# A change to a kernel

A Trainium2 kernel in raw Bass. Each change is traced through the code before it is run; then its result is given, and at the end why.

## The inputs

From the reference program:

~~~python
D_MODEL = 1024
BATCH = 1
SEQ = 512
DEPTH = 2
DEC_BATCH = 1
DEC_SEQ = 512
PAST_LEN = 128
GRID_W = 64
EPS = 1e-6
MLA_HEADS = 8
QK_NOPE = 64
QK_ROPE = 32
V_DIM = 64
Q_LORA = 256
KV_LORA = 256
ROPE_THETA = 10000.0
ATTN_BLOCK = 128
MLA_WIDTH = MLA_HEADS * V_DIM
NA_HEADS = 8
NA_DIM = 64
NA_WIN_H = 8
NA_WIN_W = 16
NA_WIDTH = NA_HEADS * NA_DIM
MIX0_WIDTH = MLA_WIDTH + NA_WIDTH
IN0_SIZES = (Q_LORA, KV_LORA, QK_ROPE, NA_WIDTH, NA_WIDTH, NA_WIDTH, MIX0_WIDTH)
IN0_WIDTH = sum(IN0_SIZES)
ML_HEADS = 4
ML_INNER = 2 * D_MODEL
ML_DIM = ML_INNER // ML_HEADS
ML_CONV = 5
QKV_BLOCK = 4
QKV_NB = ML_INNER // QKV_BLOCK
ML_CHUNK = 128
N_EVEN = (DEPTH + 1) // 2
N_ODD = DEPTH // 2
kernel_name = 'hybrid_mla_natten_mlstm_encoder'
~~~

The reference program's inputs, by name, type and shape:

~~~text
x_prompt: float32 [1, 512, 1024]
x_sample: float32 [1, 512, 1024]
c_prompt: float32 [1, 1024]
c_sample: float32 [1, 1024]
g_norm: float32 [2, 1024]
w_ada: float32 [2, 1024, 3072]
b_ada: float32 [2, 3072]
g_final: float32 [1024]
w_in0: float32 [1, 1024, 3104]
g_qlat: float32 [1, 256]
g_kvlat: float32 [1, 256]
w_uq: float32 [1, 256, 768]
w_ukv: float32 [1, 256, 1024]
na_rpb: float32 [1, 8, 15, 31]
w_out0: float32 [1, 1024, 1024]
w_in1: float32 [1, 1024, 4096]
conv_w: float32 [1, 5, 2048]
conv_b: float32 [1, 2048]
w_q: float32 [1, 512, 4, 4]
w_k: float32 [1, 512, 4, 4]
w_v: float32 [1, 512, 4, 4]
w_gate: float32 [1, 6144, 16]
b_gate: float32 [1, 16]
g_mh: float32 [1, 2048]
skip: float32 [1, 2048]
w_out1: float32 [1, 2048, 1024]
~~~

## The kernel

This version passes the check below. Parts that the changes do not touch are left out, as marked.

~~~python
from collections import namedtuple
import concourse.bass as bass
from concourse import mybir
F32 = mybir.dt.float32
F32R = mybir.dt.float32r
ALU = mybir.AluOpType
ACT = mybir.ActivationFunctionType
AX = mybir.AxisListType
P = 128
D = 1024
T = 512
G = 2
DC = D // P
# ... lines 14 to 24 left out
IC = INNER // P
# ... lines 26 to 33 left out
VA = dict(c=(0, 16), gn=(16, 32), bada=(32, 80), gfin=(80, 88), gq=(88, 90), gkv=(90, 92), convb=(92, 108))
# ... lines 35 to 37 left out
for _n, _w in (("ident", P), ("blk", 32), ("ones", P), ("mf", 1), ("mb", 1), ("eps", 1), ("one", 1), ("mhalf", 1), ("pad", 3),
# ... lines 39 to 46 left out
N_ZEARLY = 3
B_ZEARLY, B_XM, B_Z, B_OUT1 = 33, 33 + N_ZEARLY, 49, 65
B_END = 81
SLOTS = 3
PAIRS = 2
PER_GROUP = dict(
    a_act=4, a_dve=4, b_act=10, b_full=13, b_kn=4, b_kn_act=4, b_kpe=1, b_kpes=7, b_qr=4, b_qr_act=4, b_rs=1, b_kt=1, b_t0=2, b_t1=3, b_v=4, b_vf=4, blk_done=81,
    c_exp=24, c_max=24, c_nrm=24, c_pa=24, c_pd=24, c_pv=24, c_ri=24, c_s=24, c_t=48, d_hi=8, d_o=8, d_tmp=8, e_conv=80, e_xc=16,
    e_xm=16, f_colc=2, f_dve=9, f_pe=3, f_row=4, f_sc=4, fin_ms=1, fin_rs=1, fin_y=8, g_Am=8, g_D=56, g_P=32, g_Pn=16,
    g_ab=128, g_ar=16, g_dve=80, g_fac=32, g_hn=16, g_kf=16, g_kh=16, g_kk=16, g_mv=16, g_num=16, g_ph=16, g_pt=16, g_rs=16,
    g_s=16, g_skx=16, g_t=16, g_tr=16, g_u=16, g_v=16, g_vf=16, g_vh=16, g_xh=16, g_xs=16, h_hi=16, h_lo=16, h_scaled=16,
    kr_done=1, lat_ln=2, lat_ms=2, lat_ready=4, lat_rstd=2, lat_sq=4, ln_done=1, ms_full=2, naqk_hi=8, naqk_lo=8, nav_full=4, nav_out=4,
    nx_add=7, nx_ln=1, nx_ms=1, nx_sq=8, rstd_done=2, sg_done=8, sg_in0=64, sg_in1=64, sg_out0=64, sg_out1=64, shl=0,
    sq_added=14, sq_done=16, t2_band=8, t2_in0=48, t2_in1=48, t2_in2=32, t2_out=128, t2_raw0=64, t2_raw1=64, up_hi=8, up_lo=8, u_hi=16, u_lo=16, u_z=16,
# ... lines 61 to 70 stand in the diff
    sg_kept = nc.dram_tensor("sg_kept", (DC, P, T), F32, kind="Internal").ap()
    x_kept = nc.dram_tensor("x_kept", (P, DC * T), F32, kind="Internal").ap()
    t2_masked = nc.dram_tensor("t2_masked", (HEADS, P, T), F32, kind="Internal").ap()
    sems = {}
    def sem(name):
        if name not in sems:
            sems[name] = nc.alloc_semaphore(name)
        return sems[name]
# ... lines 79 to 81 left out
    def take(n, at=None):
# ... lines 83 to 89 left out
    def take_r(name, n, at=None):
# ... lines 91 to 96 left out
    def cst(name, rows=P):
        a, b = CONST[name]
        return const[0:rows, a:b]
    ident = cst("ident")
    vecA, vecB = take(P), take(P)
    mod = take(2 * 24 * G).rearrange("p (l c g) -> p l c g", l=2, g=G)
    scl = take(2 * DC * G).rearrange("p (l c g) -> p l c g", l=2, g=G)
    siluc = take(DC * G)
    bif = take(2)
    shl = take_r("shl", 2 * G * DC).rearrange("p (k s) -> p k s", s=2 * G)
    zb = take(N_ZEARLY * G)
# ... lines 108 to 111 left out
    xT = chunks(take(DC * T), T)
# ... lines 113 to 116 left out
    whi = take_r("w_hi", PAIRS * DC * P).rearrange("p (s k n) -> p s k n", s=PAIRS, k=DC)
    wlo = take_r("w_lo", PAIRS * DC * P).rearrange("p (s k n) -> p s k n", s=PAIRS, k=DC)
# ... lines 119 to 121 left out
    acc = take(T)
    LAYER = free[0]
# ... lines 124 to 181 left out
    y_rstd = take(T, at=V0)
# ... lines 183 to 199 left out
    sq1 = chunks(take(2 * T, at=L1), T)
    u_H = pair("u_h", LAYER, LAYER + IC * T, n=IC)
# ... lines 202 to 221 left out
    PS = [nc.alloc_psum_tensor(f"ps{n}", [P, 2 * T], F32) for n in range(4)]
    def ps(n):
        return PS[n // 2][:, n % 2 * T:n % 2 * T + T]
    def ps2(n):
        return PS[n][:, :]
    def va(name, n=0):
        return vecA[:, VA[name][0] + n:VA[name][0] + n + 1]
# ... lines 229 to 234 stand in the diff
    TURN_BANK = (5, 6, 6)
    MOD_SET = 7
    N_AT = 4
    groups = []
    def ada_part(p, k, q, n):
        col = 2 * DC * p + 4 * q
        l, c = divmod(col, 3 * DC)
# ... lines 242 to 247 left out
    def ada_step(pe, p, k, parts):
        for q in range(4):
            if p:
                pe.wait_ge(sem(f"ada_in{q // 2}"), 16 * (DC * (p - 1) + k + 1))
            last = pe.matmul(ps(ADA_BANK[p])[32 * q:32 * q + G], siluc[:, G * k:G * k + G], parts[q],
# ... lines 253 to 264 left out
    def ada_add(dve, p):
        dve.wait_ge(sem("ada_T"), p + 1)
        lo = VA["bada"][0] + 2 * DC * p
        o = mod.rearrange("p l c g -> p (l c) g")[:, 2 * DC * p:2 * DC * (p + 1)].rearrange("p (q n) g -> p q n g", q=4)
        src = ps(TURN_BANK[p]).rearrange("p (n q r) -> p q n r", n=4, q=4)[:, :, :, 0:G]
        bias = vecA[:, lo:lo + 2 * DC].rearrange("p (q n) -> p q n", q=4).unsqueeze(3).to_broadcast([P, 4, 4, G])
        dve.tensor_tensor(o, src, bias, ALU.add).then_inc(sem("mod_set"), 1)
        if p != 1:
# ... lines 273 to 275 left out
            for g in range(G):
                dve.scalar_tensor_tensor(scl[:, l, :, g], mod[:, l, DC:2 * DC, g], 1.0, vecA[:, at_gn:at_gn + DC], ALU.add, ALU.mult)\
# ... lines 278 to 281 left out
    def p_sync(sp):
# ... lines 283 to 285 left out
        for k in range(DC):
            if k == 1:
                sp.dma_start(xT, xs[0]).then_inc(sem("xT_in"), 16)
# ... lines 289 to 332 left out
    def p_scalar(act):
# ... lines 334 to 342 left out
        for c in range(DC):
            groups[0].act_h(act, 0, 0, h_A, which=(c,))
            if 2 <= c < 2 + IC - F_LATE:
# ... lines 346 to 348 left out
                act.activation(Gt[:, n], b[:, 0:P], ACT.Copy).then_inc(sem("p_kept"), 1)
                act.activation(BDv[:, n], b[:, P:2 * P], ACT.Copy).then_inc(sem("p_kept"), 1)
                act.activation(Weff[:, 2 * n:2 * n + 2, 0:16], b[:, 2 * P:2 * P + 32].rearrange("p (a n) -> p a n", a=2), ACT.Copy)\
                    .then_inc(sem("p_kept"), 1)
    def p_vector(dve):
# ... lines 354 to 359 left out
        def expand(c):
            for w in range(3):
                a = Araw[:, w, c, :].unsqueeze(1).to_broadcast([P, 32, 4])
                dve.tensor_tensor(X[:, w, c, :].rearrange("p (n i) -> p n i", i=4), a, blk, ALU.mult).then_inc(sem("p_X"), 1)
# ... lines 364 to 410 left out
    def group(g):
        def at(name, n):
            return PER_GROUP[name] * g + n
        def wait_split(pe, b):
            pe.wait_ge(sem("w_lo"), at("w_lo", b + 1))
        def act_split(act, b):
# ... lines 417 to 420 left out
            if n >= PAIRS:
                act.wait_ge(sem("blk_done"), n - PAIRS + 1)
            cols = slice(0, ROPE if b == B_KR else P)
            act.activation(whi[:, n % PAIRS, :, cols], wring[:, n % SLOTS, :, cols], ACT.Copy).then_inc(sem("w_hi"), 1)
        def dve_split(dve, b):
# ... lines 426 to 429 left out
            if b == B_KR:
                dve.tensor_tensor(whi[:, n % PAIRS, :, ROPE:2 * ROPE], wring[:, n % SLOTS, :, 0:ROPE],
                                  whi[:, n % PAIRS, :, 0:ROPE].bitcast(F32), ALU.subtract).then_inc(sem("w_lo"), 1)
# ... lines 433 to 435 left out
        def pair_of(b):
            return (B_END * g + b) % PAIRS
        def stream_weights(sp, consumed_to):
            while streamed[0] < min(B_END * g + consumed_to + PAIRS + SLOTS, B_END * G):
# ... lines 440 to 442 left out
                sp.dma_start(wring[:, n % SLOTS], blocks_in[n % B_END].rearrange("p (k n) -> p k n", k=DC)).then_inc(sem(f"w_in{n % SLOTS}"), 16)
                streamed[0] += 1
        def three(pe, o, stationary, moving, first, final):
            pe.matmul(o, stationary[0], moving[0], start=first, stop=False)
            pe.matmul(o, stationary[0], moving[1], start=False, stop=False)
            return pe.matmul(o, stationary[1], moving[0], start=False, stop=final)
        def pool_squares(pool, n, sqb):
            for c in range(DC - 1):
                pool.wait_ge(sem("sq_done"), at("sq_done", DC * (n - 1) + c + 1))
                if c == 0:
                    pool.tensor_copy(acc, sqb[:, 0]).then_inc(sem("sq_added"), 1)
                else:
                    pool.wait_ge(sem("sq_added"), at("sq_added", (DC - 1) * (n - 1) + c))
                    pool.tensor_tensor(acc, acc, sqb[:, c % 2], ALU.add).then_inc(sem("sq_added"), 1)
        def pe_mean_square(pe, n, bank, sqb):
            pe.wait_ge(sem("sq_added"), at("sq_added", (DC - 1) * n))
            pe.matmul(ps(bank), cst("ones"), acc, start=True, stop=False)
            pe.wait_ge(sem("sq_done"), at("sq_done", DC * n))
            pe.matmul(ps(bank), cst("ones"), sqb[:, (DC - 1) % 2], start=False, stop=True).then_inc(sem("ms_full"), 1)
        def dve_h(dve, n, l, h, src, splits={}, which=range(DC + 1)):
            for c in which:
# ... lines 464 to 470 left out
                if c >= 1:
                    k = c - 1
                    dve.wait_ge(sem("h_hi"), at("h_hi", DC * n + k + 1))
                    dve.scalar_tensor_tensor(h[1][:, k], htmp[:, k % 2], mod[:, l, k, g:g + 1], h[0][:, k].bitcast(F32),
                                             ALU.add, ALU.subtract).then_inc(sem("h_lo"), 1)
        def act_h(act, n, l, h, which=range(DC)):
            for c in which:
                act.wait_ge(sem("h_scaled"), at("h_scaled", DC * n + c + 1))
                act.activation(h[0][:, c], htmp[:, c % 2], ACT.Identity, bias=mod[:, l, c, g:g + 1]).then_inc(sem("h_hi"), 1)
        def pe_project_two(pe, b, outs, src, h_use):
            steps = [(e, k) for k in range(DC - 2) for e in range(2)] + [(0, DC - 2), (0, DC - 1), (1, DC - 2), (1, DC - 1)]
            for e, k in steps:
# ... lines 483 to 488 left out
                if k == DC - 1:
                    last.then_inc(sem("blk_done"), 1)
        def pe_project(pe, b, out_ap, src):
# ... lines 492 to 495 left out
            last.then_inc(sem("blk_done"), 1)
        def pe_project_narrow(pe, b, out_ap, src):
            wait_split(pe, b)
            for k in range(DC):
                for n in range(2):
                    last = pe.matmul(out_ap[0:2 * ROPE], whi[:, pair_of(b), k, 0:2 * ROPE], src[n][:, k],
                                     start=(k == 0 and n == 0), stop=(k == DC - 1 and n == 1))
            last.then_inc(sem("blk_done"), 1)
        def n_square(act, src, c):
            if c >= 2:
                act.wait_ge(sem("nx_add"), at("nx_add", c - 1))
            act.activation(nsq[:, c % 2], src[:, c], ACT.Square).then_inc(sem("nx_sq"), 1)
        def n_gpsimd(pool):
            for c in range(DC - 1):
# ... lines 510 to 512 left out
                else:
                    pool.wait_ge(sem("nx_add"), at("nx_add", c))
                    pool.tensor_tensor(nacc, nacc, nsq[:, c % 2], ALU.add).then_inc(sem("nx_add"), 1)
        def n_tensor(pe, bank):
            pe.wait_ge(sem("nx_add"), at("nx_add", DC - 1))
            pe.matmul(ps(bank), cst("ones"), nacc, start=True, stop=False)
            pe.wait_ge(sem("nx_sq"), at("nx_sq", DC))
            pe.matmul(ps(bank), cst("ones"), nsq[:, (DC - 1) % 2], start=False, stop=True).then_inc(sem("nx_ms"), 1)
        def n_rstd(act, bank):
            act.preload_act_table(ACT.Ln)
            act.wait_ge(sem("nx_ms"), at("nx_ms", 1))
            act.activation(rstd, ps(bank), ACT.Ln, bias=cst("eps"), scale=1.0 / D).then_inc(sem("nx_ln"), 1)
            act.wait_ge(sem("nx_ln"), at("nx_ln", 1))
            act.activation(rstd, rstd, ACT.Exp, scale=-0.5).then_inc(sem("rstd_done"), 1)
        def fin_tensor(pe, bank):
            pe.wait_ge(sem("sq_added"), at("sq_added", (DC - 1) * 2))
            pe.matmul(ps(bank), cst("ones"), acc, start=True, stop=False)
            pe.wait_ge(sem("sq_done"), at("sq_done", DC * 2))
            pe.matmul(ps(bank), cst("ones"), sq1[:, (DC - 1) % 2], start=False, stop=True).then_inc(sem("ms_full"), 1)
        def fin_rstd(act, bank):
            act.preload_act_table(ACT.Ln)
            act.wait_ge(sem("ms_full"), at("ms_full", 2))
            act.activation(y_rstd, ps(bank), ACT.Ln, bias=cst("eps"), scale=1.0 / D).then_inc(sem("fin_ms"), 1)
            act.wait_ge(sem("fin_ms"), at("fin_ms", 1))
            act.activation(y_rstd, y_rstd, ACT.Exp, scale=-0.5).then_inc(sem("fin_rs"), 1)
        def fin_scale(dve, j):
            dve.wait_ge(sem("fin_rs"), at("fin_rs", 1))
            dve.wait_ge(sem("x_gfin"), at("x_gfin", j + 1))
            dve.tensor_tensor(xT[:, j], xT[:, j], y_rstd, ALU.mult).then_inc(sem("fin_y"), 1)
# ... lines 542 to 547 stand in the diff
                sp.dma_start(uq, up_q).then_inc(sem("up_in"), 16)
                sp.dma_start(ukv, up_kv).then_inc(sem("up_in"), 16)
            def bias_tables(h):
                if h < HEADS:
                    if h >= 2:
                        sp.wait_ge(sem("t2_band"), at("t2_band", h - 1))
                    src = bass.AP(tensor=rpb_pad.tensor, offset=h * BLK_W * RPB_R * 2 * BLK_W,
# ... lines 555 to 559 left out
            for b in range(B_OUT0):
                if b == 1:
                    if g == 0:
                        sp.wait_ge(sem("p_fold"), IC)
                    else:
                        sp.wait_ge(sem("blk_done"), B_END * g + 1)
# ... lines 566 to 570 left out
                stream_weights(sp, b + 1)
                if g and 5 <= b < 5 + DC:
                    groups[g - 1].fin_out(sp, b - 5)
# ... lines 574 to 581 left out
            stream_weights(sp, B_OUT0)
        def a_gpsimd(pool):
# ... lines 584 to 587 left out
            band = cst("band").rearrange("p (b c) -> p b c", b=2).unsqueeze(2).to_broadcast(parts)
            edge = cst("edge").unsqueeze(2).unsqueeze(3).to_broadcast(parts)
# ... lines 590 to 600 left out
        def a_tensor(pe):
# ... lines 602 to 622 left out
            for b in range(B_OUT0):
                if b == B_NAQK + 4:
                    for n in range(2):
                        if n == 1 and g:
                            pe.wait_ge(sem("fin_ms"), g)
                        pe.wait_ge(sem("lat_sq"), at("lat_sq", 2 * (n + 1)))
                        for c in range(2):
                            last = pe.matmul(ps(5 + n), cst("ones"), lsq[:, 2 * n + c], start=(c == 0), stop=(c == 1))
                        last.then_inc(sem("lat_ms"), 1)
                if b == 0 and g:
                    pe.wait_ge(sem("x_upd"), at("x_upd", -4))
# ... lines 634 to 660 left out
        def a_vector(dve):
            for b in range(B_OUT0):
                if b < B_NAQK and b % 2:
                    dve.wait_ge(sem("blk_done"), at("blk_done", b + 1))
# ... lines 665 to 672 left out
                if B_NAV <= b < B_KR and b % 2:
                    dve.wait_ge(sem("blk_done"), at("blk_done", b + 1))
# ... lines 675 to 704 left out
        def a_scalar(act):
            def nav_evict(c):
                act.wait_ge(sem("nav_full"), at("nav_full", c + 1))
                act.activation(nav[:, :, 2 * c:2 * c + 2], ps(7 if c % 2 else 4).rearrange("p (m h d) -> p m h d", m=TM, h=2),
                               ACT.Copy).then_inc(sem("nav_out"), 1)
            for b in range(B_OUT0):
                if b == 3 and g:
                    groups[g - 1].fin_rstd(act, FIN_BANK)
                if b == B_NAQK + 2:
                    for c in range(4):
                        act.wait_ge(sem("a_dve" if c % 2 else "a_act"), at("a_dve" if c % 2 else "a_act", c // 2 + 1))
                        act.activation(lsq[:, c], lat[:, c], ACT.Square).then_inc(sem("lat_sq"), 1)
                if b == B_NAV:
                    for n in range(2):
                        act.wait_ge(sem("lat_ms"), at("lat_ms", n + 1))
                        act.activation(lnl[:, n], ps(5 + n), ACT.Ln, bias=cst("eps"), scale=1.0 / LAT)\
                            .then_inc(sem("lat_ln"), 1)
                    for n in range(2):
                        act.wait_ge(sem("lat_ln"), at("lat_ln", n + 1))
                        act.activation(lrs[:, n], lnl[:, n], ACT.Exp, scale=-0.5).then_inc(sem("lat_rstd"), 1)
                if b < B_NAQK and b % 2 == 0:
                    act.wait_ge(sem("blk_done"), at("blk_done", b + 1))
                    act.activation(lat[:, b], ps(b % 4), ACT.Copy).then_inc(sem("a_act"), 1)
                if B_NAQK <= b < B_NAV:
                    n = b - B_NAQK
                    act.wait_ge(sem("blk_done"), at("blk_done", b + 1))
# ... lines 731 to 734 left out
                    else:
                        act.activation(nak[0][:, n - 4], ps(b % 4), ACT.Copy).then_inc(sem("naqk_hi"), 1)
                if B_NAV <= b < B_KR and b % 2 == 0:
                    act.wait_ge(sem("blk_done"), at("blk_done", b + 1))
                    act.activation(by_block(navT[:, (b - B_NAV) % 2]), in_blocks(ps(b % 4)), ACT.Copy).then_inc(sem("a_act"), 1)
                if b == B_KR:
                    act.wait_ge(sem("blk_done"), at("blk_done", b + 1))
                    act.activation(kr[0:2 * ROPE], ps(b % 4)[0:2 * ROPE], ACT.Copy).then_inc(sem("kr_done"), 1)
                if b >= B_GATE:
                    c = b - B_GATE
                    act.wait_ge(sem("blk_done"), at("blk_done", b + 1))
                    if c == 0 and g:
                        act.wait_ge(sem("fin_y"), DC * g)
# ... lines 748 to 753 left out
                if B_GATE <= b < B_GATE + 4:
                    if b == B_GATE:
                        act.wait_ge(sem("up_in"), at("up_in", 32))
                        if g:
                            act.wait_ge(sem("y_out"), 16 * DC * g)
# ... lines 759 to 761 left out
                    for n in (b - B_GATE, b - B_GATE + 4):
                        act.activation(up_pieces[n][1], up_pieces[n][0], ACT.Copy).then_inc(sem("up_hi"), 1)
# ... lines 764 to 767 left out
        def b_scalar(act):
            for n in range(2):
                act.wait_ge(sem("b_full"), at("b_full", J_QPE + n + 1))
                act.activation(qpe[:, n], b_bank(J_QPE + n), ACT.Copy, scale=QS).then_inc(sem("b_act"), 1)
# ... lines 772 to 777 left out
            for h in range(4, HEADS):
                lo = 32 * (h % 4)
                act.activation(qcat[64:96, h], t0[lo:lo + 32, 1], ACT.Copy).then_inc(sem("b_qr_act"), 1)
            for p in range(2, 4):
                act.wait_ge(sem("b_full"), at("b_full", J_KN + p + 1))
                for e in range(2):
                    act.activation(kcat[0:64, 2 * p + e], b_bank(J_KN + p)[64 * e:64 * e + 64], ACT.Copy).then_inc(sem("b_kn_act"), 1)
            if g == 0:
                act.wait_ge(sem("mod_set"), MOD_SET)
                act.activation(shl[:, :, 0:G], mod[:, 1, 0:DC, :], ACT.Copy).then_inc(sem("shl"), 1)
        def b_vector(dve):
# ... lines 789 to 794 left out
            dve.tensor_tensor(t0[0:ROPE, 2], b_bank(J_KR)[ROPE:2 * ROPE], cst("cos")[ROPE:2 * ROPE], ALU.mult).then_inc(sem("b_kt"), 1)
            dve.tensor_tensor(t1[0:ROPE, 2], b_bank(J_KR)[0:ROPE], cst("sin", ROPE), ALU.mult).then_inc(sem("b_t1"), 1)
            dve.wait_ge(sem("b_t1"), at("b_t1", 1))
            dve.wait_ge(sem("b_kt"), at("b_kt", 1))
            dve.tensor_tensor(kcat[64:96, 0], t0[0:32, 2], t1[0:32, 2], ALU.add).then_inc(sem("b_kpe"), 1)
            for k in range(2):
                dve.wait_ge(sem("b_full"), at("b_full", J_QR + k + 1))
                dve.tensor_tensor(t1[:, k], b_bank(J_QR + k), cst("sin"), ALU.mult).then_inc(sem("b_t1"), 1)
                dve.wait_ge(sem("b_t1"), at("b_t1", 2 + k))
                dve.wait_ge(sem("b_t0"), at("b_t0", 1 + k))
                if k:
                    dve.tensor_tensor(t0[:, 1], t0[:, 1], t1[:, 1], ALU.add).then_inc(sem("b_rs"), 1)
                else:
                    for h in range(4):
                        lo = 32 * h
                        dve.tensor_tensor(qcat[64:96, h], t0[lo:lo + 32, 0], t1[lo:lo + 32, 0], ALU.add).then_inc(sem("b_qr"), 1)
# ... lines 811 to 815 left out
        def b_gpsimd(pool):
            for n in range(2):
                pool.wait_ge(sem(f"sg_out{n}"), at(f"sg_out{n}", 16 * (DC // 2)))
            for k in range(2):
                pool.wait_ge(sem("b_act"), at("b_act", k + 1))
                pool.tensor_tensor(t0[:, k], qpe[:, k], cst("cos"), ALU.mult).then_inc(sem("b_t0"), 1)
# ... lines 822 to 854 left out
        def attention_pair(j):
            if j >= MLA_END:
                return HEADS + j - MLA_END, 0
            quad, e = divmod(j, 2)
# ... lines 859 to 865 left out
        def c_sync(sp):
            def bias(h):
# ... lines 868 to 890 left out
        def c_tensor(pe):
# ... lines 892 to 901 left out
            def score_pair(j):
                u, half = attention_pair(j)
# ... lines 904 to 922 left out
            def score_quad(j):
                u, half = attention_pair(j)
# ... lines 925 to 953 left out
            def values_of_two(j):
                u, half = attention_pair(j)
# ... lines 956 to 1011 left out
        def c_vector(dve):
# ... lines 1013 to 1015 left out
            for i in range(HALVES + 7):
# ... lines 1017 to 1023 left out
                if i < HALVES:
                    u, half = attention_pair(i)
# ... lines 1026 to 1101 left out
                    pe.wait_ge(sem("x_upd"), at("x_upd", j - 3))
# ... lines 1103 to 1107 left out
                last.then_inc(sem("blk_done"), 1)
# ... lines 1109 to 1112 left out
                pe.wait_ge(sem("x_upd"), at("x_upd", 5 + Z_BANK[c]))
                if c == 0 and g == 0:
                    pe.wait_ge(sem("x_upd"), at("x_upd", 7))
# ... lines 1116 to 1126 left out
                last.then_inc(sem("blk_done"), 1)
# ... lines 1128 to 1132 left out
                dve.wait_ge(sem("blk_done"), at("blk_done", B_OUT0 + j + 1))
# ... lines 1134 to 1136 left out
                    .then_inc(sem("x_upd"), 1)
# ... lines 1138 to 1147 left out
                act.wait_ge(sem("x_upd"), at("x_upd", j + 1))
                act.activation(y_E[0][:, j], xT[:, j], ACT.Copy, scale=scl[:, 1, j, g:g + 1]).then_inc(sem("y_hi"), 1)
                if j >= 2:
                    act.wait_ge(sem("sq_added"), at("sq_added", j - 1))
                act.activation(sq[:, j % 2], xT[:, j], ACT.Square).then_inc(sem("sq_done"), 1)
# ... lines 1153 to 1155 left out
            sp.wait_ge(sem("x_upd"), at("x_upd", DC))
# ... lines 1157 to 1172 left out
        def pe_first_two(pe):
            for e, part in ((0, range(6)), (1, range(4)), (0, (6, 7)), (1, range(4, DC))):
# ... lines 1175 to 1180 left out
                if k == DC - 1:
                    last.then_inc(sem("blk_done"), 1)
        def act_up(act):
            act.preload_act_table(ACT.Ln)
            act.wait_ge(sem("ms_full"), at("ms_full", 1))
            act.activation(rstd, ps(MS_BANK), ACT.Ln, bias=cst("eps"), scale=1.0 / D).then_inc(sem("ln_done"), 1)
            act.wait_ge(sem("ln_done"), at("ln_done", 1))
            act.activation(rstd, rstd, ACT.Exp, scale=-0.5).then_inc(sem("rstd_done"), 1)
            def early_silu(c):
                act.wait_ge(sem("z_norm"), at("z_norm", c + 1))
                act.activation(sz[:, c % 2], sz[:, c % 2], ACT.Silu, bias=zb[:, G * c + g:G * c + g + 1]).then_inc(sem("z_sg"), 1)
# ... lines 1192 to 1200 left out
            for c in range(IC):
                act.wait_ge(sem("blk_done"), at("blk_done", B_XM + c + 1))
                act.activation(xm[:, c], up_bank(c), ACT.Copy).then_inc(sem("e_xm"), 1)
# ... lines 1204 to 1208 left out
        def act_silu(act, c):
            act.wait_ge(sem("e_conv"), at("e_conv", TAPS * (c + 1)))
            act.activation(xc[:, c], yconv[:, c % 2], ACT.Silu, bias=va("convb", c)).then_inc(sem("e_xc"), 1)
        def dve_up(dve):
# ... lines 1213 to 1215 left out
            if g == 0:
                dve.wait_ge(sem("blk_done"), at("blk_done", B_XM))
                parts = ps(BIAS_BANK)[:, 0:2 * N_ZEARLY * G].rearrange("p (e s r) -> p e r s", s=2, r=G)
                dve.tensor_reduce(zb.rearrange("p (e r) -> p e r", r=G), parts, AX.X, ALU.add).then_inc(sem("z_bias"), 1)
            def early_z(c):
                dve.wait_ge(sem("blk_done"), at("blk_done", B_ZEARLY + c + 1))
                if c >= 2:
                    dve.wait_ge(sem(f"z_out{c % 2}"), at(f"z_out{c % 2}", 16 * (c // 2)))
                dve.tensor_tensor(sz[:, c % 2], ps(Z_BANK[c]), rstd, ALU.mult).then_inc(sem("z_norm"), 1)
            for c in range(2):
                early_z(c)
            for c in range(IC):
# ... lines 1228 to 1234 left out
                dve.tensor_scalar(y, src, vb("convw", 2 * IC + c), None, ALU.mult).then_inc(sem("e_conv"), 1)
                for n, t in enumerate((0, 1, 3, 4)):
# ... lines 1237 to 1239 left out
                    dve.scalar_tensor_tensor(y[:, lo:hi], src[:, lo + d:hi + d], vb("convw", t * IC + c),
                                             y[:, lo:hi], ALU.mult, ALU.add).then_inc(sem("e_conv"), 1)
# ... lines 1242 to 1253 left out
        def pe_gate_sum(pe):
            pe.wait_ge(sem("f_sc"), at("f_sc", 1))
            pe.matmul(ps(GATE_BANK)[0:40], cst("sel"), gate_part, start=True, stop=True).then_inc(sem("f_pe"), 1)
# ... lines 1257 to 1260 left out
        def e_sync(sp):
# ... lines 1262 to 1308 left out
            sp.dma_start(xT.rearrange("p c w -> p (c w)"), x_kept).then_inc(sem("x_back"), 16)
            z_back(3, (2, 3))
            stream_weights(sp, B_END)
        def e_gpsimd(pool):
# ... lines 1313 to 1329 left out
            def norm_factors(h, m):
                n = 4 * h + m
                pool.wait_ge(sem("g_mv"), at("g_mv", n + 1))
                pool.tensor_scalar(hln[:, m:m + 1], mv[:, m, 1:2], cst("eps"), None, ALU.add).then_inc(sem("g_fac"), 1)
                pool.wait_ge(sem("g_fac"), at("g_fac", 2 * n + 1))
                pool.tensor_tensor(hrs[:, m:m + 1], hln[:, m:m + 1], cst("mhalf"), ALU.pow).then_inc(sem("g_fac"), 1)
# ... lines 1336 to 1338 left out
            def times_z(h):
                for c in range(HC):
# ... lines 1341 to 1343 left out
                    pool.tensor_tensor(xc[:, n], xc[:, n], sz[:, n % 2], ALU.mult).then_inc(sem("u_z"), 1)
# ... lines 1345 to 1373 left out
        def e_tensor(pe):
# ... lines 1375 to 1409 left out
            def scores(h, part):
                pe.wait_ge(sem("g_xs"), at("g_xs", 4 * h + 4))
                for i in part:
                    if h > 0:
                        pe.wait_ge(sem("g_P"), at("g_P", 8 * (h - 1) + 2 * (i + 1)))
                    for c in range(HC):
                        if i == 0:
                            pe.wait_ge(sem("g_kk"), at("g_kk", 4 * h + c + 1))
                        last = three(pe, ps(i), (xcs[0][:, c, i * P:(i + 1) * P], xcs[1][:, c, i * P:(i + 1) * P]),
# ... lines 1419 to 1438 left out
            def values(h):
                pe.wait_ge(sem("g_v"), at("g_v", 4 * h + 4))
                for m in range(TM):
                    for s in range(TM):
                        if m == 0:
                            pe.wait_ge(sem("g_pt"), at("g_pt", 4 * h + s + 1))
                        last = three(pe, ps(4 + m), (pts[0][:, s, m * P:(m + 1) * P], pts[1][:, s, m * P:(m + 1) * P]),
                                     (Vs[0][:, s], Vs[1][:, s]), s == 0, s == TM - 1)
                    last.then_inc(sem("g_num"), 1)
            def back(h):
                pe.wait_ge(sem("g_hn"), at("g_hn", 4 * h + 4))
                for c in range(HC):
                    if h + 1 < ML_H:
                        pe.wait_ge(sem("g_v"), at("g_v", 4 * (h + 1) + c + 1))
                    for m in range(TM):
# ... lines 1454 to 1461 stand in the diff
                    pe.wait_ge(sem("g_u"), at("g_u", IC))
                wait_split(pe, b)
                for k in range(DC):
                    c = half * DC + k
                    pe.wait_ge(sem("u_lo"), at("u_lo", c + 1))
                    last = three(pe, ps(j), (whi[:, pair_of(b), k], wlo[:, pair_of(b), k]),
                                 (u_H[0][:, c], u_H[1][:, c]), c == 0, c == IC - 1)
                last.then_inc(sem("blk_done"), 1)
# ... lines 1470 to 1502 left out
            for b in range(B_TAIL + 1, B_END):
                if b == B_TAIL + N_AT + 2 and g + 1 < G:
                    groups[g + 1].n_tensor(pe, 7)
                if b == B_TAIL + 8 and g + 1 < G:
                    pe.wait_ge(sem("nx_ln"), g + 1)
                out1(b)
        def e_scalar(act):
            def hi_keys(h):
                for c in range(HC):
# ... lines 1512 to 1516 left out
                    act.activation(kks[0][:, c], ps(c + (4 if h else 0)), ACT.Copy).then_inc(sem("g_kh"), 1)
            def hi_values(h):
                for i, n in enumerate(V_ORDER[h]):
                    act.wait_ge(sem("g_vf"), at("g_vf", 4 * h + i + 1))
                    act.activation(Vs[0][:, n], ps(4 + n), ACT.Copy).then_inc(sem("g_vh"), 1)
            def decay(h, i):
# ... lines 1523 to 1528 left out
                for d in range(2):
# ... lines 1530 to 1534 left out
                    if hi > lo:
                        act.activation(sl[:, lo:hi], Abc[:, d, lo:hi], ACT.Exp, bias=a).then_inc(sem("g_D"), 1)
            def normalise(h, m):
                act.wait_ge(sem("g_rs"), at("g_rs", 4 * h + m + 1))
                act.activation(xm[:, h * HC + m], ps(4 + m), ACT.Identity, bias=hrs[:, 4 + m:5 + m],
                               scale=hrs[:, m:m + 1]).then_inc(sem("g_hn"), 1)
            def hi_u(h, part=range(HC)):
                act.wait_ge(sem("g_tr"), at("g_tr", 4 * h + 4))
                for c in part:
                    n = h * HC + c
                    act.wait_ge(sem("u_z"), at("u_z", n + 1))
                    act.activation(u_H[0][:, n], xc[:, n], ACT.Copy).then_inc(sem("u_hi"), 1)
# ... lines 1547 to 1550 left out
            for c in range(N_ZEARLY, IC):
                if c == N_ZEARLY:
                    act_silu(act, IC - 1)
                if c == F_PART:
                    act.wait_ge(sem("f_pe"), at("f_pe", 1))
                    act.activation(gate_part, ps(GATE_BANK), ACT.Copy).then_inc(sem("f_sc"), 1)
                act.wait_ge(sem("blk_done"), at("blk_done", B_Z + c + 1))
# ... lines 1558 to 1562 left out
                if c == F_PART + 1:
                    act.wait_ge(sem("f_row"), at("f_row", 1))
                    act.activation(gE, gE, ACT.Exp, scale=-1.0).then_inc(sem("f_sc"), 1)
                    act.wait_ge(sem("f_sc"), at("f_sc", 2))
                    act.activation(gE, gE, ACT.Ln, bias=cst("one", 8)).then_inc(sem("f_sc"), 1)
                if c == F_PART + 1:
                    hi_keys(0)
                if c == F_A + 1:
                    act.wait_ge(sem("f_row"), at("f_row", 4))
                    act.activation(gE, gE, ACT.Exp, scale=-1.0).then_inc(sem("f_sc"), 1)
# ... lines 1573 to 1580 left out
            for h in range(ML_H):
# ... lines 1582 to 1584 left out
                for s in range(TM):
                    act.wait_ge(sem("g_t"), at("g_t", 4 * h + s + 1))
                    act.activation(pts[0][:, s], ps(4 + s), ACT.Copy).then_inc(sem("g_ph"), 1)
# ... lines 1588 to 1605 left out
            for b in range(B_TAIL + 1, B_END):
                n = b - B_TAIL
                if g + 1 < G and n > N_AT:
                    if n == N_AT + 2:
                        groups[g + 1].n_rstd(act, 7)
                    if N_AT + 3 <= n < N_AT + 3 + DC:
                        groups[g + 1].act_h(act, 0, 0, h_A, (n - N_AT - 3,))
                act_split(act, b + PAIRS)
                if n == 1:
                    hi_u(ML_H - 1, (2, 3))
                if g + 1 < G and n <= N_AT:
                    if n == 1:
                        act.wait_ge(sem("xn_in"), 16 * (g + 1))
# ... lines 1619 to 1625 stand in the diff
                    act.activation(sq1[:, j % 2], xT[:, j], ACT.Square).then_inc(sem("sq_done"), 1)
                    act.wait_ge(sem("sq_done"), at("sq_done", DC + j + 1))
                    act.activation(xT[:, j], xT[:, j], ACT.Copy, scale=va("gfin", j)).then_inc(sem("x_gfin"), 1)
        def e_vector(dve):
            dves, gates = [0], [0]
            def link(ins):
                dves[0] += 1
# ... lines 1633 to 1638 left out
            def blend(o, fwd, bwd):
                chain(dve.tensor_scalar(o, fwd, cst("mf", 8), None, ALU.mult))
                chain(dve.scalar_tensor_tensor(o, bwd, cst("mb", 8), o, ALU.mult, ALU.add))
            def gate_rows():
                dve.memset(gOnes, 1.0)
                dve.wait_ge(sem("f_pe"), at("f_pe", 2))
                chain(dve.tensor_scalar(gF, ps(GATE_BANK)[32:40], bif[0:8, 1:2], None, ALU.add))
                dve.scalar_tensor_tensor(gE, gF, -1.0, gF, ALU.mult, ALU.max).then_inc(sem("f_row"), 1)
                dve.tensor_scalar(gI, ps(GATE_BANK)[0:8], bif[0:8, 0:1], None, ALU.add).then_inc(sem("f_row"), 1)
            def forget_sums():
                dve.wait_ge(sem("f_sc"), at("f_sc", 3))
                chain(dve.scalar_tensor_tensor(gF, gF, 0.0, gE, ALU.min, ALU.subtract))
                dve.tensor_tensor_scan(gB, gOnes, gF, 0.0, ALU.mult, ALU.add)
                chain(dve.tensor_tensor_scan(gR[:, ::-1], gOnes, gF[:, ::-1], 0.0, ALU.mult, ALU.add))
                blend(gB, gB, gR)
            def running_maxima():
# ... lines 1655 to 1657 left out
                dve.tensor_tensor_scan(gI, gOnes, gA, 0.0, ALU.mult, ALU.max)
                chain(dve.tensor_tensor_scan(gR[:, ::-1], gOnes, gA[:, ::-1], 0.0, ALU.mult, ALU.max))
                blend(gI, gI, gR)
                dve.tensor_tensor(gE, gB, gI, ALU.add).then_inc(sem("f_row"), 1)
            def gate_columns():
                dve.wait_ge(sem("f_pe"), at("f_pe", 3))
                src = ps(GATE_BANK)[:, 0:64].rearrange("p (m k r) -> p m k r", m=4, k=2)
                dve.tensor_scalar(cols[:, :, 0], src[:, :, 0], -1.0, None, ALU.mult).then_inc(sem("f_colc"), 1)
# ... lines 1666 to 1676 left out
            def weights(h, i):
# ... lines 1678 to 1681 left out
                for d in range(2):
                    lo, hi = reach(d, i)
                    dve.scalar_tensor_tensor(sl[d][:, lo:hi], ps(i)[:, lo:hi], ML_D ** -0.5, sl[d][:, lo:hi],
                                             ALU.mult, ALU.mult, accum_out=den[:, i, d:d + 1]).then_inc(sem("g_P"), 1)
# ... lines 1686 to 1699 left out
                dve.scalar_tensor_tensor(Pn[:, i, lo:hi], sl[1][:, lo:hi], r[:, 1:2], Pn[:, i, lo:hi],
                                         ALU.mult, ALU.add).then_inc(sem("g_Pn"), 1)
# ... lines 1702 to 1778 left out
            lo_u(ML_H - 1, (2, 3))
            dve.wait_ge(sem("x_back"), at("x_back", 16))
            for b in range(B_TAIL + 2, B_END):
                n = b - B_TAIL
                if g + 1 < G and N_AT + 3 <= n < N_AT + 4 + DC:
                    if n == N_AT + 3:
                        dve.wait_ge(sem("rstd_done"), 2 * (g + 1) + 1)
# ... lines 1786 to 1797 stand in the diff
        @block.sync
        def _(sp):
            p_sync(sp)
# ... lines 1801 to 1809 stand in the diff
            for group_ in groups:
                group_.a_gpsimd(pool)
                group_.e_gpsimd(pool)
        @block.tensor
        def _(pe):
            p_tensor(pe)
# ... lines 1816 to 1837 stand in the diff
    def put(name, v, rows=P):
        a, b = CONST[name]
        c[0:rows, a:b] = v
    put("ident", np.eye(P))
    perm = np.zeros((P, P))
    for b in range(0, P, 32):
        for m in range(16):
# ... lines 1845 to 1848 left out
    put("ones", 1.0)
# ... lines 1850 to 1862 left out
    put("eps", EPS)
# ... lines 1864 to 1873 left out
def vectors(a):
# ... lines 1875 to 1881 left out
    for tile, name, key in ((VA, "gn", "g_norm"), (VA, "bada", "b_ada"), (VA, "gfin", "g_final"), (VA, "gq", "g_qlat"),
# ... lines 1883 to 1886 left out
def blocks(w_in0, w_out0, w_in1, w_out1):
# ... lines 1888 to 1891 left out
    for b in range(B_END):
# ... lines 1893 to 1908 left out
        else:
            j, half = out1_block(b)
# ... lines 1911 to 1915 left out
    both = np.concatenate([w[..., a:e].reshape(2, P, -1) for a, e in parts], axis=2)
# ... lines 1917 to 1953 left out
~~~

## The check

Each version is built for the chip and then run in the instruction-level simulator with its race detector on. The run must end, and the outputs must be finite and agree with the reference within bounds. A version can fail by a data race, a semaphore race, a deadlock, NaN or inf, wrong values, a read of memory that it has not written, or a refusal by the build. The simulator fills memory that was never written with NaN and refuses most reads of bytes that still belong to an earlier tile.

## Change 1, to the kernel above

~~~diff
--- before.py
+++ after.py
@@ -61,10 +61,14 @@
     up_in=32, w_lo=81, x_back=16, x_gfin=8, x_out=16, x_upd=16, y_hi=8, y_lo=8, z_bias=0, z_in0=128, z_in1=128, z_norm=3,
     z_out0=128, z_out1=128, z_sg=16)
 Group = namedtuple("Group", "a_sync a_gpsimd a_tensor a_scalar a_vector e_sync e_gpsimd e_tensor e_scalar e_vector act_split dve_split stream_weights"
-                           " dve_h act_h n_square n_gpsimd n_tensor n_rstd fin_tensor fin_rstd fin_scale fin_out")
+                           " dve_h act_h n_square n_gpsimd n_tensor n_rstd fin_tensor fin_rstd fin_scale fin_out last_tensor last_out")
 def out1_block(b):
-    quad, n = divmod(b - B_OUT1, 8)
-    return 4 * quad + n % 4, n // 4
+    n = b - B_OUT1
+    if n < 8:
+        return n % 4, n // 4
+    if n < 14:
+        return 4 + (n - 8) % 3, (n - 8) // 3
+    return DC - 1, n - 14
 def trunk(nc, xs, rows_in, fold_in, w_ada, blocks_in, up_q, up_kv, rpb_pad, const_in, out):
     a_rows = nc.dram_tensor("a_rows", (2 * ML_H, T), F32, kind="Internal").ap()
     z_kept = nc.dram_tensor("z_kept", (IC, P, T), F32, kind="Internal").ap()
@@ -229,6 +233,8 @@
     def vb(name, n=0):
         return vecB[:, VB[name][0] + n:VB[name][0] + n + 1]
     streamed = [0]
+    LAST_BANK, LAST_MS_BANK = (DC - 1, 4), (6, 5)
+    COL_HALVES = (slice(0, T // 2), slice(T // 2, T))
     ADA_STEPS = 2 * DC
     ADA_AT = {b: s for s, b in enumerate((1, 3, 4, 6, 7, 9, 10, 12, 14, 15, 17, 18, 20, 21, 22, 23))}
     ADA_BANK = (7, 7, 5)
@@ -542,6 +548,36 @@
         def fin_out(eng, j):
             eng.wait_ge(sem("fin_y"), at("fin_y", j + 1))
             eng.dma_start(out[g, j * P:(j + 1) * P, :], xT[:, j]).then_inc(sem("y_out"), 16)
+        def last_tensor(pe, part):
+            t = COL_HALVES[part]
+            pe.wait_ge(sem("sq_added"), at("sq_added", (DC - 1) * 2))
+            pe.matmul(ps(LAST_MS_BANK[part])[:, t], cst("ones"), acc[:, t], start=True, stop=False)
+            pe.wait_ge(sem("sq_done"), at("sq_done", DC * 2 + part))
+            pe.matmul(ps(LAST_MS_BANK[part])[:, t], cst("ones"), sq1[:, (DC - 1) % 2, t], start=False, stop=True).then_inc(sem("ms_full"), 1)
+        def last_square(act, part):
+            t, j = COL_HALVES[part], DC - 1
+            act.wait_ge(sem("x_upd"), at("x_upd", 2 * DC + part))
+            act.wait_ge(sem("sq_added"), at("sq_added", (DC - 1) + j - 1))
+            act.activation(sq1[:, j % 2, t], xT[:, j, t], ACT.Square).then_inc(sem("sq_done"), 1)
+            act.wait_ge(sem("sq_done"), at("sq_done", 2 * DC + part))
+            act.activation(xT[:, j, t], xT[:, j, t], ACT.Copy, scale=va("gfin", j)).then_inc(sem("x_gfin"), 1)
+        def last_rstd(act, part):
+            t = COL_HALVES[part]
+            act.wait_ge(sem("ms_full"), at("ms_full", 2 + part))
+            act.activation(y_rstd[:, t], ps(LAST_MS_BANK[part])[:, t], ACT.Ln, bias=cst("eps"), scale=1.0 / D).then_inc(sem("fin_ms"), 1)
+            act.wait_ge(sem("fin_ms"), at("fin_ms", 1 + part))
+            act.activation(y_rstd[:, t], y_rstd[:, t], ACT.Exp, scale=-0.5).then_inc(sem("fin_rs"), 1)
+        def last_scale(dve, part, js):
+            t = COL_HALVES[part]
+            dve.wait_ge(sem("fin_rs"), at("fin_rs", 1 + part))
+            for j in js:
+                dve.wait_ge(sem("x_gfin"), at("x_gfin", j + 1 + (part if j == DC - 1 else 0)))
+                dve.tensor_tensor(xT[:, j, t], xT[:, j, t], y_rstd[:, t], ALU.mult).then_inc(sem("fin_y"), 1)
+        def last_out(sp):
+            for part, t in enumerate(COL_HALVES):
+                for j in range(DC):
+                    sp.wait_ge(sem("fin_y"), at("fin_y", DC * part + j + 1))
+                    sp.dma_start(out[g, j * P:(j + 1) * P, t], xT[:, j, t]).then_inc(sem("y_out"), 16)
         FIN_BANK = 6
         def a_sync(sp):
             def latent_weights():
@@ -1454,8 +1490,24 @@
                         last = pe.transpose(ps(4 + c)[:, m * P:(m + 1) * P],
                                             xm[:, h * HC + m, c * P:(c + 1) * P], ident)
                     last.then_inc(sem("g_tr"), 1)
+            def last_columns(pe, part):
+                t = COL_HALVES[part]
+                if part:
+                    pe.wait_ge(sem("x_upd"), at("x_upd", DC + 5))
+                for c in range(IC):
+                    b = B_END - 2 + c // DC
+                    if part == 0 and c % DC == 0:
+                        wait_split(pe, b)
+                    last = three(pe, ps(LAST_BANK[part])[:, t], (whi[:, pair_of(b), c % DC], wlo[:, pair_of(b), c % DC]),
+                                 (u_H[0][:, c, t], u_H[1][:, c, t]), c == 0, c == IC - 1)
+                    if part == 1 and c == 5:
+                        last_tensor(pe, 0)
+                last.then_inc(sem("blk_done"), 1)
             def out1(b):
                 j, half = out1_block(b)
+                if g == G - 1 and b >= B_END - 2:
+                    last_columns(pe, b - (B_END - 2))
+                    return
                 if j < 4:
                     pe.wait_ge(sem("g_P"), at("g_P", 8 * ML_H))
                 else:
@@ -1619,7 +1671,12 @@
                     for c in range(2 * n - 2, 2 * n):
                         groups[g + 1].n_square(act, x_next, c)
                 j, half = out1_block(b)
-                if half:
+                if g == G - 1 and b >= B_END - 2:
+                    part = b - (B_END - 2)
+                    act.preload_act_table(ACT.Ln)
+                    last_square(act, part)
+                    last_rstd(act, part)
+                elif half:
                     act.wait_ge(sem("x_upd"), at("x_upd", DC + j + 1))
                     if j >= 2:
                         act.wait_ge(sem("sq_added"), at("sq_added", (DC - 1) + j - 1))
@@ -1786,12 +1843,23 @@
                     groups[g + 1].dve_h(dve, 0, 0, h_A, x_next, which=(n - N_AT - 3,))
                 dve_split(dve, b + PAIRS)
                 j, half = out1_block(b)
-                if half:
+                if g == G - 1 and b >= B_END - 2:
+                    part = b - (B_END - 2)
+                    t = COL_HALVES[part]
+                    if part:
+                        last_scale(dve, 0, range(4))
+                    dve.wait_ge(sem("blk_done"), at("blk_done", b + 1))
+                    dve.scalar_tensor_tensor(xT[:, j, t], ps(LAST_BANK[part])[:, t], mod[:, 1, 16 + j, g:g + 1], xT[:, j, t], ALU.mult, ALU.add)\
+                        .then_inc(sem("x_upd"), 1)
+                    if part:
+                        last_scale(dve, 0, range(4, DC))
+                        last_scale(dve, 1, range(DC))
+                elif half:
                     dve.wait_ge(sem("blk_done"), at("blk_done", b + 1))
                     dve.scalar_tensor_tensor(xT[:, j], ps(j), mod[:, 1, 16 + j, g:g + 1], xT[:, j],
                                              ALU.mult, ALU.add).then_inc(sem("x_upd"), 1)
         return Group(a_sync, a_gpsimd, a_tensor, a_scalar, a_vector, e_sync, e_gpsimd, e_tensor, e_scalar, e_vector, act_split, dve_split,
-                     stream_weights, dve_h, act_h, n_square, n_gpsimd, n_tensor, n_rstd, fin_tensor, fin_rstd, fin_scale, fin_out)
+                     stream_weights, dve_h, act_h, n_square, n_gpsimd, n_tensor, n_rstd, fin_tensor, fin_rstd, fin_scale, fin_out, last_tensor, last_out)
     groups.extend(group(g) for g in range(G))
     LAST = groups[G - 1]
     with nc.Block() as block:
@@ -1801,9 +1869,8 @@
             for group_ in groups:
                 group_.a_sync(sp)
                 group_.e_sync(sp)
-            for j in range(DC):
-                LAST.fin_out(sp, j)
-            sp.wait_ge(sem("y_out"), 16 * DC * G)
+            LAST.last_out(sp)
+            sp.wait_ge(sem("y_out"), 16 * DC * (G + 1))
         @block.gpsimd
         def _(pool):
             groups[0].n_gpsimd(pool)
@@ -1816,22 +1883,19 @@
             for group_ in groups:
                 group_.a_tensor(pe)
                 group_.e_tensor(pe)
-            LAST.fin_tensor(pe, 6)
+            LAST.last_tensor(pe, 1)
         @block.scalar
         def _(act):
             p_scalar(act)
             for group_ in groups:
                 group_.a_scalar(act)
                 group_.e_scalar(act)
-            LAST.fin_rstd(act, 6)
         @block.vector
         def _(dve):
             p_vector(dve)
             for group_ in groups:
                 group_.a_vector(dve)
                 group_.e_vector(dve)
-            for j in range(DC):
-                LAST.fin_scale(dve, j)
 def constants():
     import numpy as np
     c = np.zeros((P, CONST_W), np.float32)
~~~

### Trace

1. The diff, in order.
- `Group` gains `last_tensor`, `last_out`; `out1_block` reorders the 16 output blocks.
- New `LAST_BANK = (7, 4)`, `LAST_MS_BANK = (6, 5)` and `COL_HALVES` (0:256, 256:512).
- New `last_tensor`, `last_square`, `last_rstd`, `last_scale`, `last_out` touch `acc`, `sq1`, `xT`, `y_rstd`, and `sq_done`, `x_gfin`, `ms_full`, `fin_ms`, `fin_rs`, `fin_y`, `y_out`.
- `last_columns` replaces the last two blocks of the last group (banks 7 and 4, `blk_done`).
- The scalar and vector loops get matching branches.
- The tail of each engine loses its `fin_*` calls; sync waits for `16 * DC * (G + 1)`.

2. `out1_block` by hand, with n = b - 65. n=0..3 gives j=0..3 half 0; n=4..7 gives j=0..3 half 1; n=8,9,10 gives j=4,5,6 half 0; n=11,12,13 gives the same j, half 1; n=14,15 gives j=7, halves 0 and 1. All 16 pairs appear once. The host's `blocks` calls the same function (`j, half = out1_block(b)`), so weights follow the order.

3. Does the order of `x_upd` change for its waiters? Within a group the first 8 come from out0, then half-1 blocks give 9..12 (j=0..3), 13,14,15 (j=4,5,6), 16 (j=7). That is still DC+j+1, so the wait for `at("x_upd", DC + j + 1)` and the next group's `at("x_upd", -4)` (value 12 of the group) mean what they meant.

4. Does bank 7 clash with the next group's mean square in group 0? `n_tensor(pe, 7)` runs at n=6, and PE waits `nx_ln` at n=8. This takes `B_TAIL` = 65, which the vector range up to n=15 requires. Bank 7 is now touched first at n=14, later than before. It closes.

5. Weights of the last two blocks, g=1: b=79 and 80 are global 160 and 161, pairs 0 and 1. Part 0 runs c=0..15: `wait_split(pe, 79)` at c=0 and `wait_split(pe, 80)` at c=8. The split of block 80 is issued by ACT and DVE at b=78, and needs `blk_done` 79 of the group, given by block 78. No cycle. Part 0 raises `blk_done` to 80 while pair 0 is still wanted by part 1; a refill would be global block 162, which is B_END * G and does not exist. The early return in the split functions is left out, but those calls with b+2 past the end are unchanged.

6. `last_columns` drops the `u_lo` and `g_u` waits. Blocks at n=8..13 on the same PE queue already waited `g_u` to IC and, for half 1, `u_lo` to 16. These waits precede it in queue order, so bank 7 and `u_H` are ready.

7. PSUM banks. Part 1 writes bank 4 after `x_upd` DC+5 = 13, the update of j=4, its last reader. Bank 6 is written by `last_tensor(pe, 0)` at c=5 of part 1, after `sq_done` 16; ACT raises that only after `x_upd` 16, which DVE raises after its j=6 read and its own completed increments through 15. Bank 5 follows the same chain. ACT reads bank 6 while PE writes 4; DVE reads 7 or 4, never a bank in use elsewhere. `start=True` clears bits over the whole bank, as the Trainium skill's PSUM page says; the open group in bank 4 is untouched by a start in bank 6.

8. Squares. ACT for j=0..6 raises `sq_done` to 15. `last_square` part 0 waits `x_upd` 16 and `sq_added` 7+6 = 13. Pool reaches 13 after c=5, the last reader of `sq1[:, 1]`. It writes columns 0:256 and raises 16, part 1 writes 256:512 and raises 17. PE waits 16 + part, plus `sq_added` 14 for `acc`. Pool never reads chunk 7. The in-place `Copy` waits for the square: 16, then 17. It closes.

9. `ms_full` in the group is 1 from the first mean square, then 2 and 3; `last_rstd` waits 2 and 3. `fin_ms` and `fin_rs` have one per group: 2 and 3 absolute for g=1, with waits 1+1 and 1+2. Ln completes before Exp runs in place. `x_gfin` goes 1..7, then 8 and 9; `last_scale` waits 8 for j=7 part 0, and 9 for part 1. Counts exceed `PER_GROUP` only in the final group, so no later base is shifted.

10. Deadlock question: DVE at n=15 calls `last_scale(dve, 0, range(4))` before waiting `blk_done` 81. It needs `fin_rs`, hence ACT, hence `ms_full` 2 from PE at c=5 of part 1. PE there needs `x_upd` 13, `sq_added` 14 and `sq_done` 16. These depend on DVE's n=14 update, already issued, and on Pool's c=6. ACT's n=14 body holds both square and rstd of part 0, and waits on nothing from part 1 of DVE. The chain ends.

11. Output. DVE raises `fin_y` in the order part 0 j=0..7, then part 1 j=0..7, values 1..16 of the group; `last_out` waits `DC * part + j + 1`. DMAs: 8 for group 0, 16 for group 1, so 24 * 16 = 384 = 16 * 8 * 3, equal to the final wait. Only the full total is waited on here, so the DMA page's warning in the Trainium skill about intermediate sums with several DMAs in flight does not bite. The earlier wait at 128 sits before anything that can lead to `last_out`.

12. Overlap in `xT`: DVE may scale `xT[:, 7, 0:256]` while ACT squares and scales `xT[:, 7, 256:512]`; outgoing DMA reads only finished halves. Columns are disjoint and each half is passed on by a semaphore.

13. `y_rstd`: formerly written after every out1 matmul of the last group, through `ms_full`. Now ACT writes columns 0:256 after c=5 of part 1, while PE still reads `u_H` c=6..15 and pair weights. `u_H` spans `LAYER` for 2 * IC * T floats. The value of `V0` is left out, so disjointness cannot be shown or refuted. `sq1` at `L1` is already written during out1; `V0` has no such earlier witness in print.

14. Legality: ACT and DVE read PSUM as fp32 and write SBUF; 256-column matmuls lie inside one bank; `Square` and `Copy` after the Ln preload are filler functions in every table set, per the Trainium skill's ScalarE page.

15. Forecast: counts, banks and ordering all close. The riskiest new access whose guard is printed is the bank 4 rewrite, closed by `pe.wait_ge(sem("x_upd"), at("x_upd", DC + 5))`. The remaining doubt is a possible race on `y_rstd` if `V0` lies within `u_H`, which no printed line shows. A pass is expected.

Verdict before the run: it passes the check (chance of passing: 80 in 100).

### Result

The version passed the check. It also gave the right result on a Trainium2 chip.

## Why change 1 passed

A near version failed with a data race:

~~~text
PsumBankConflict: PSUM bank conflict (core 0): DVE READ(ps3) and the earlier PE WRITE(ps3) both use PSUM bank 7, partitions 0-31, and nothing orders them: the earlier instruction is PE instruction #6485 and engine DVE is only synchronized with PE instructions through #6467.
Prior Instruction I-9728 :  PE Matmult out=[dt.float32@ps3_set+768:[[1024, 128], [1, 256]]] in=[dt.float32r@u_h_hi_138_set+2816:[[8192, 128], [1, 256]], dt.float32r@w_lo_65_set+640:[[2048, 128], [1, 128]]] start_tensor_calc=False stop_tensor_calc=False tile_size=(128, 128) tile_position=(0, 0) 
[cut]
~~~

From that version to this one (the hunks that bear on the fault; 2 others are left out):

~~~diff
--- before.py
+++ after.py
@@ -234,4 +234,5 @@
         return vecB[:, VB[name][0] + n:VB[name][0] + n + 1]
     streamed = [0]
+    LAST_BANK, LAST_MS_BANK = (DC - 1, 4), (6, 5)
     COL_HALVES = (slice(0, T // 2), slice(T // 2, T))
     ADA_STEPS = 2 * DC
@@ -548,10 +549,10 @@
             eng.wait_ge(sem("fin_y"), at("fin_y", j + 1))
             eng.dma_start(out[g, j * P:(j + 1) * P, :], xT[:, j]).then_inc(sem("y_out"), 16)
-        def last_tensor(pe, bank, part):
+        def last_tensor(pe, part):
             t = COL_HALVES[part]
             pe.wait_ge(sem("sq_added"), at("sq_added", (DC - 1) * 2))
-            pe.matmul(ps(bank)[:, t], cst("ones"), acc[:, t], start=True, stop=False)
+            pe.matmul(ps(LAST_MS_BANK[part])[:, t], cst("ones"), acc[:, t], start=True, stop=False)
             pe.wait_ge(sem("sq_done"), at("sq_done", DC * 2 + part))
-            pe.matmul(ps(bank)[:, t], cst("ones"), sq1[:, (DC - 1) % 2, t], start=False, stop=True).then_inc(sem("ms_full"), 1)
+            pe.matmul(ps(LAST_MS_BANK[part])[:, t], cst("ones"), sq1[:, (DC - 1) % 2, t], start=False, stop=True).then_inc(sem("ms_full"), 1)
         def last_square(act, part):
             t, j = COL_HALVES[part], DC - 1
@@ -561,8 +562,8 @@
             act.wait_ge(sem("sq_done"), at("sq_done", 2 * DC + part))
             act.activation(xT[:, j, t], xT[:, j, t], ACT.Copy, scale=va("gfin", j)).then_inc(sem("x_gfin"), 1)
-        def last_rstd(act, bank, part):
+        def last_rstd(act, part):
             t = COL_HALVES[part]
             act.wait_ge(sem("ms_full"), at("ms_full", 2 + part))
-            act.activation(y_rstd[:, t], ps(bank)[:, t], ACT.Ln, bias=cst("eps"), scale=1.0 / D).then_inc(sem("fin_ms"), 1)
+            act.activation(y_rstd[:, t], ps(LAST_MS_BANK[part])[:, t], ACT.Ln, bias=cst("eps"), scale=1.0 / D).then_inc(sem("fin_ms"), 1)
             act.wait_ge(sem("fin_ms"), at("fin_ms", 1 + part))
             act.activation(y_rstd[:, t], y_rstd[:, t], ACT.Exp, scale=-0.5).then_inc(sem("fin_rs"), 1)
@@ -1492,12 +1493,14 @@
             def last_columns(pe, part):
                 t = COL_HALVES[part]
+                if part:
+                    pe.wait_ge(sem("x_upd"), at("x_upd", DC + 5))
                 for c in range(IC):
                     b = B_END - 2 + c // DC
                     if part == 0 and c % DC == 0:
                         wait_split(pe, b)
-                    last = three(pe, ps(DC - 1)[:, t], (whi[:, pair_of(b), c % DC], wlo[:, pair_of(b), c % DC]),
+                    last = three(pe, ps(LAST_BANK[part])[:, t], (whi[:, pair_of(b), c % DC], wlo[:, pair_of(b), c % DC]),
                                  (u_H[0][:, c, t], u_H[1][:, c, t]), c == 0, c == IC - 1)
                     if part == 1 and c == 5:
-                        last_tensor(pe, FIN_BANK, 0)
+                        last_tensor(pe, 0)
                 last.then_inc(sem("blk_done"), 1)
             def out1(b):
@@ -1847,5 +1850,5 @@
                         last_scale(dve, 0, range(4))
                     dve.wait_ge(sem("blk_done"), at("blk_done", b + 1))
-                    dve.scalar_tensor_tensor(xT[:, j, t], ps(j)[:, t], mod[:, 1, 16 + j, g:g + 1], xT[:, j, t], ALU.mult, ALU.add)\
+                    dve.scalar_tensor_tensor(xT[:, j, t], ps(LAST_BANK[part])[:, t], mod[:, 1, 16 + j, g:g + 1], xT[:, j, t], ALU.mult, ALU.add)\
                         .then_inc(sem("x_upd"), 1)
                     if part:
~~~

The risky spot is the tail of the last group. PE starts columns 256:512 of chunk 7 while DVE may still be reading columns 0:256 of it. Disjoint columns do not help: by the Trainium skill's PSUM page, two engines on one bank and quadrant collide whatever the columns.

`LAST_BANK, LAST_MS_BANK = (DC - 1, 4), (6, 5)` puts part 0 in bank 7 and part 1 in bank 4. `pe.wait_ge(sem("x_upd"), at("x_upd", DC + 5))` waits for 13, the update of j=4, the last reader of bank 4.

The near version used `ps(DC - 1)[:, t]` for both parts. Its message names a PE write at `ps3_set+768`, which is bank 7 from column 256. The inputs `u_h_hi` +2816 (5·512+256) and `w_lo` +640 (5·128) make it the third product of c=5 in part 1. Instruction #6485 is 18 after #6467, exactly the six triples c=0..5. So DVE was synchronized only to the end of part 0, and its read is likely the part 0 update.

The mean squares are split for a similar reason. The `acc` matmul of part 1 stands before its `sq_done` wait. In a shared bank 6, no printed wait would order it after ACT's Ln read of part 0; that pair is in no message shown. Bank 5 avoids it.

The trace in hindsight. The forecast was right; step 7 decided it.
Step 7 is false in "Bank 6 is written by `last_tensor(pe, 0)` at c=5 of part 1, after `sq_done` 16". The first matmul, on `acc`, follows only `sq_added` 14. That still closes: Pool's 14 needs `sq_done` 15, which ACT raises after `x_upd` 15, DVE's j=6 update.
Step 14 claims more than its source in "`Square` and `Copy` after the Ln preload are filler functions in every table set". The ScalarE page names relu, copy, identity and abs; it does not name Square.
Step 13 rested on the left-out `V0`. The pass settles the `y_rstd` doubt for the checker, and the chip run gave the right result. Step 5 left the split functions' early return unread.

To carry over. When a PSUM output is split by columns so that one engine reads a half while PE writes the other, check that the halves sit in different banks and that PE waits for the new bank's last reader before its first matmul there.
